# A change to a kernel

A Trainium2 kernel in raw Bass. Each change is traced through the code before it is run; then its result is given, and at the end why.

## The inputs

From the reference program:

~~~python
D_MODEL = 2048
BATCH = 1
SEQ = 256
DEPTH = 1
N_META = 16
BLOCK = 128
PAD = BLOCK - N_META
ATT_WIDTH = D_MODEL // 2
ATT_HEAD_DIM = 64
ATT_Q_HEADS = ATT_WIDTH // ATT_HEAD_DIM
ATT_KV_HEADS = 2
ATT_GROUP = ATT_Q_HEADS // ATT_KV_HEADS
ATT_KV_WIDTH = ATT_KV_HEADS * ATT_HEAD_DIM
WINDOW = 128
ROPE_THETA = 10000.0
RET_WIDTH = D_MODEL - ATT_WIDTH
RET_HEAD_DIM = 256
RET_HEADS = RET_WIDTH // RET_HEAD_DIM
MIX_WIDTH = ATT_WIDTH + RET_WIDTH
SPLITS = [ATT_WIDTH,
          ATT_WIDTH + ATT_KV_WIDTH,
          ATT_WIDTH + 2 * ATT_KV_WIDTH,
          ATT_WIDTH + 2 * ATT_KV_WIDTH + RET_WIDTH,
          ATT_WIDTH + 2 * ATT_KV_WIDTH + 2 * RET_WIDTH,
          ATT_WIDTH + 2 * ATT_KV_WIDTH + 3 * RET_WIDTH]
IN_COLS = ATT_WIDTH + 2 * ATT_KV_WIDTH + 4 * RET_WIDTH
PEER_HEADS = 8
PEER_N_KEYS = 128
PEER_N_EXPERTS = PEER_N_KEYS * PEER_N_KEYS
PEER_D_KEY = 256
PEER_HALF = PEER_D_KEY // 2
PEER_TOPK = 16
PEER_TOKEN_BLOCK = 128
LN_EPS = 1e-5
def setup_inputs(seed: int = 0) -> dict:
    key = jax.random.key(seed)
    ks = jax.random.split(key, 16)
    nrm = lambda k, shape: jax.random.normal(k, shape, jnp.float32)
    x = nrm(ks[0], (BATCH, SEQ, D_MODEL))
    meta_tokens = nrm(ks[1], (N_META, D_MODEL))
    ln_in_g = 1.0 + 0.02 * nrm(ks[2], (D_MODEL,))
    ln_in_b = 0.02 * nrm(ks[3], (D_MODEL,))
    beta = DEEPNORM_BETA
    col_scale = jnp.concatenate([
        jnp.ones((ATT_WIDTH + ATT_KV_WIDTH,), jnp.float32),
        jnp.full((ATT_KV_WIDTH,), beta, jnp.float32),
        jnp.ones((2 * RET_WIDTH,), jnp.float32),
        jnp.full((RET_WIDTH,), beta, jnp.float32),
        jnp.ones((RET_WIDTH,), jnp.float32)])
    w_in = nrm(ks[4], (DEPTH, D_MODEL, IN_COLS)) * (D_MODEL ** -0.5) * col_scale
    att_sinks = 0.5 * nrm(ks[5], (DEPTH, ATT_Q_HEADS))
    w_out = nrm(ks[6], (DEPTH, MIX_WIDTH, D_MODEL)) * (MIX_WIDTH ** -0.5) * beta
    ln_mix_g = 1.0 + 0.02 * nrm(ks[7], (DEPTH, D_MODEL))
    ln_mix_b = 0.02 * nrm(ks[8], (DEPTH, D_MODEL))
    peer_wq = nrm(ks[9], (DEPTH, D_MODEL, PEER_HEADS * PEER_D_KEY)) * (D_MODEL ** -0.5)
    peer_subkeys = nrm(ks[10], (DEPTH, PEER_HEADS, 2, PEER_N_KEYS, PEER_HALF)) * (PEER_HALF ** -0.5)
    peer_u = nrm(ks[11], (DEPTH, PEER_N_EXPERTS, D_MODEL)) * (D_MODEL ** -0.5)
    peer_v = nrm(ks[12], (DEPTH, PEER_N_EXPERTS, D_MODEL)) * beta
    ln_ffn_g = 1.0 + 0.02 * nrm(ks[13], (DEPTH, D_MODEL))
    ln_ffn_b = 0.02 * nrm(ks[14], (DEPTH, D_MODEL))
    return {"x": x, "meta_tokens": meta_tokens, "ln_in_g": ln_in_g, "ln_in_b": ln_in_b,
            "w_in": w_in, "att_sinks": att_sinks, "w_out": w_out,
            "ln_mix_g": ln_mix_g, "ln_mix_b": ln_mix_b,
            "peer_wq": peer_wq, "peer_subkeys": peer_subkeys, "peer_u": peer_u, "peer_v": peer_v,
            "ln_ffn_g": ln_ffn_g, "ln_ffn_b": ln_ffn_b}
def setup_inputs(seed=0):
    import zlib
    import numpy as np
    out = dict(_drawn_inputs(seed))
    spreads = {}
    factors = {'att_sinks': 8.0, 'ln_ffn_g': 2.779, 'ln_ffn_b': 2.788}
    for name, (base, spread) in spreads.items():
        noise = np.random.default_rng([zlib.crc32(name.encode()), seed]).standard_normal(out[name].shape)
        drawn = base * np.exp(spread * noise) if base else spread * noise
        out[name] = __import__('jax').numpy.asarray(drawn.astype(out[name].dtype))
    for name, factor in factors.items():
        out[name] = (out[name] * factor).astype(out[name].dtype)
    return out
~~~

## The kernel

This version passes the check below. Parts that the changes do not touch are left out, as marked.

~~~python
import math
from contextlib import ExitStack
import concourse.bass as bass
from concourse import mybir
F32 = mybir.dt.float32
F32R = mybir.dt.float32r
U32 = mybir.dt.uint32
ALU = mybir.AluOpType
ACT = mybir.ActivationFunctionType
AX = mybir.AxisListType
P = 128
D = 2048
KC = D // P
META = 16
TILES = 2
TOK = TILES * P
KEYS = META + TOK
GCOLS = 512
QK = 2
LOADS = KC // QK
LATE = 3 * LOADS // 4
NRAW, NSPLIT = 4, 6
AQ_HEADS, AHD = 16, 64
RET_HEADS, RHD = 4, 256
COL_AK = AQ_HEADS * AHD
COL_RET = COL_AK + 4 * AHD
LN_EPS = 1e-5
ALPHA = 2.0 ** 0.25
NEG = -1e30
NORM_TILES = (TILES, 1, TILES, TILES)
PH, TOPK, NKEY = 8, 16, 128
PICKS = PH * TOPK
PARTS = PH
SLOTS = 4
OCT = 8
TURNS = TOPK // OCT
GROUP = 4
PAIR = GROUP // 2
BANKS = 4
ROUNDS = P // (BANKS * GROUP)
FILLS = BANKS * 2
POOL_FILLS = (3, 7)
HOT_SLOTS = 3
V_RAW, V_SPLIT = 4, 2
C_ROPE_A = 0
C_ROPE_R = C_ROPE_A + 3 * 64
C_MASK = C_ROPE_R + 3 * 256
C_DECAY = C_MASK + 144 + 256
C_END = C_DECAY + RET_HEADS * 2 * TOK
def projection_groups():
    groups = [("aq", 0, 512, (0, 1)), ("aq", 512, 512, (0, 1)), ("akv", COL_AK, 256, (0, 1, 2))]
    width = RET_HEADS * RHD
    for pair in range(2):
        for n, kind in enumerate(("rq", "rk", "rv", "rg")):
            groups.append((kind, COL_RET + n * width + pair * 512, 512,
                           (0, 1) if kind in ("rq", "rg") else (0, 1, 2)))
    return groups
GROUPS = projection_groups()
def schedule():
    rope = lambda g: [("rope", g, b) for b in GROUPS[g][3]]
    copy = lambda g: [("copy", g, b) for b in GROUPS[g][3]]
    att = [(g, t) for g in range(2) for t in range(TILES)]
    s = [("ln", "in"), ("proj", 0), ("ln", "meta"), ("proj", 1)] + rope(0) + [("proj", 2)] + rope(1) + copy(2)
    s += [("proj", 3)] + rope(2) + [("proj", 4)] + rope(3) + [("attS", *att[0])]
    s += [("proj", 5)] + rope(4) + [("attO", *att[0]), ("attS", *att[1])] + copy(5)
    s += [("proj", 6), ("attO", *att[1]), ("attS", *att[2])] + copy(6)
    s += [("proj", 7), ("retS", 0), ("attO", *att[2]), ("attS", *att[3]), ("retO", 0), ("retS", 1)]
    s += [("proj", 8)] + rope(7) + [("retT", 0), ("retO", 1), ("attO", *att[3])]
    s += [("proj", 9)] + rope(8) + [("retT", 1)] + copy(9) + [("retS", 2)]
    s += [("proj", 10)] + copy(10) + [("retO", 2), ("retS", 3)]
    s += [("out", 0, 0, LATE), ("retT", 2), ("retO", 3), ("retT", 3), ("out", 0, LATE, LOADS)]
    s += [("out", g, 0, LOADS) for g in (1, 2, 3)] + [("ln", "mix")]
    for g in range(4):
        s += [("pq", g), ("subT", g)]
    s += [("ps", 0), ("ps", 1)]
    return s
SCHED = schedule()
class Plan:
    def __init__(self):
        self.unit = {}
        self.readers = []
        self.t = {}
        self.d = {}
        self.stage = {}
        self.stage_t = []
        self.t_read = []
# ... lines 87 to 90 left out
        def tile(key, engines):
            self.unit[key] = len(self.readers)
            self.readers.append(tuple(engines))
        for job in SCHED:
# ... lines 95 to 100 left out
                    tile(("proj", g, b), who)
# ... lines 102 to 108 left out
                for b in range(4):
                    tile(("ps", job[1], b), ("act",))
            n_t = {"ln": 1 if job[1] == "meta" else 4 * TILES, "rope": 1, "attO": 4, "retT": 1, "subT": 1}.get(kind, 0)
            self.t[job] = list(range(nt, nt + n_t))
            nt += n_t
            for t in self.t[job]:
                last = "dve" if kind in ("ln", "retT") else "act"
                if last == "dve":
                    self.t_split[t] = len(self.t_split)
                t_counts[last] += 1
                self.t_read.append((last, t_counts[last]))
            n_d = {"attS": 4, "attO": 1, "retS": 2, "retO": 1}.get(kind, 0)
            self.d[job] = list(range(nd, nd + n_d))
            nd += n_d
            if kind == "rope":
                self.stage[job] = len(self.stage_t)
                self.stage_t.append(self.t[job][0])
        self.freed = []
        for who in self.readers:
            now = {}
            for e in who:
                counts[e] += 1
                now[e] = counts[e]
            self.freed.append(now)
PLAN = Plan()
def build(nc, x, meta, ln_in_g, ln_in_b, w_in, sinks, w_out, ln_mix_g, ln_mix_b, wq, subkeys,
          peer_u, peer_v, ln_ffn_g, ln_ffn_b, consts, ident_c, iota_c, out):
    with ExitStack() as ctx:
        sem = lambda name: ctx.enter_context(nc.semaphore(name))
        def at(name, shape, offset, dt=F32):
            return nc.alloc_sbuf_tensor_at(name, [P] + shape, dt, offset=offset)
        small = lambda name, shape, dt=F32: ctx.enter_context(nc.sbuf_tensor(name, [P] + shape, dt))
# ... lines 141 to 153 left out
        KB = 1024
# ... lines 155 to 164 left out
        r_misc = r_tab + 4 * (C_END + 2 * GCOLS)
# ... lines 166 to 174 left out
        w_raw = at("w_raw", [NRAW, QK, GCOLS], r_raw)
        w_hi = at("w_hi", [NSPLIT, QK, GCOLS], r_split, F32R)
        w_lo = at("w_lo", [NSPLIT, QK, GCOLS], r_split + NSPLIT * QK * 4 * GCOLS, F32R)
        gb = at("gb", [2, D], r_tab)
        consts_sb = at("consts_sb", [C_END], r_tab)
        ropeA = at("ropeA", [GCOLS], r_tab + 4 * C_END)
        ropeB = at("ropeB", [GCOLS], r_tab + 4 * (C_END + GCOLS))
        xm_t = at("xm", [D], r_mix)
        xm = xm_t[0:META, :]
        pqT = at("pqT", [2 * PH, TOK], r_mix)
        skT = at("skT", [2 * PH, NKEY], r_mix + 16 * KB)
        subn = at("subn", [4, P], r_mix + 24 * KB)
        work = at("work", [8 * TOK], r_work)
        prob = work[:, :].rearrange("p (h k) -> p h k", h=8)
        qT = at("qT", [8, TOK], r_qT)
        stage = at("stage", [2, GCOLS], r_misc)
        pT = at("pT", [2, 4, P], r_misc + 4 * KB)
        kT = at("kT", [2, KEYS], r_misc + 8 * KB)
        av = at("av", [3, P], r_misc + 8 * KB + 8 * KEYS)
        sT = at("sT", [5 * P], r_misc + 8 * KB + 8 * KEYS + 12 * P)
        gated = at("gated", [TILES, RHD], r_misc + 8 * KB + 8 * KEYS + 32 * P)
        r_tail = r_rest + 4 * NKEY * TOK
        grid = at("grid", [NKEY, TOK], r_rest)
        U = [at(f"U{i}", [D], r) for i, r in enumerate((r_hT, r_hT + 8 * KB, r_tail, r_tail + 8 * KB))]
        hot = [[at(f"hot{e}{i}", [2, PAIR, P], r + 2 * KB * i) for i in range(n)]
               for e, n, r in ((0, 2, r_tail + 16 * KB), (1, HOT_SLOTS, r_tail + 8 * KB))]
        turned = at("turned", [3, P], r_tail + 20 * KB)
        square = at("square", [2, 256], r_tail + 22 * KB)
        alphaI = at("alphaI", [P], r_tail + 20 * KB + 12 * P)
        halves = at("halves", [TILES, 2, PICKS], r_stream + 16 * KB)
        dots = at("dots", [TILES * PICKS], r_hT + 16 * KB)
        v_raw = [at(f"v_raw{i}", [D], r) for i, r in enumerate((r_work, r_qT, r_tail, r_tail + 8 * KB))]
        v_hi = [at(f"v_hi{i}", [D], r, F32R) for i, r in enumerate((r_hT, r_stream))]
        v_lo = [at(f"v_lo{i}", [D], r + 8 * KB, F32R) for i, r in enumerate((r_hT, r_stream))]
        g_hi = at("g_hi", [V_SPLIT, TOK], r_tail + 16 * KB, F32R)
        g_lo = at("g_lo", [V_SPLIT, TOK], r_tail + 18 * KB, F32R)
        gb_last = at("gb_last", [2, D], r_rest)
        result = at("result", [TILES, D], r_rest + 16 * KB)
        h_saved = nc.dram_tensor("h_saved", (TOK, D), F32, kind="Internal").ap()
        def psum(name, dt=F32):
            return ctx.enter_context(nc.psum_tensor(name, [P, 512], dt))
# ... lines 216 to 229 left out
        t_full, t_hi = sem("t_full"), sem("t_hi")
# ... lines 231 to 243 left out
        def rope_tab(kind, b, n):
            half = AHD // 2 if kind[0] == "a" else RHD // 2
            o = (C_ROPE_A if kind[0] == "a" else C_ROPE_R) + b * 2 * half
            return consts_sb[0:n, o:o + half], consts_sb[0:n, o + half:o + 2 * half]
# ... lines 248 to 260 left out
        def wait_used(eng, n):
            group, q = divmod(n, LOADS)
            if q == LOADS - 1:
                eng.wait_ge(pj_full, last_unit[group] + 1)
            else:
                eng.wait_ge(w_used, group * (LOADS - 1) + q + 1)
        def lo_by(n):
            return "dve" if n >= first_out + 2 * LOADS - 2 else "pool"
        def wait_split(eng, n):
            eng.wait_ge(lo_done[lo_by(n)], sum(lo_by(m) == lo_by(n) for m in range(n + 1)))
        def split_rest(eng, n):
            cols = loads[n][2]
            eng.tensor_tensor(w_lo[:, n % NSPLIT, :, 0:cols], w_raw[:, n % NRAW, :, 0:cols],
                              w_hi[:, n % NSPLIT, :, 0:cols].bitcast(F32), ALU.subtract).then_inc(lo_done[lo_by(n)], 1)
        def wait_t_read(eng, t):
            last, count = PLAN.t_read[t]
            eng.wait_ge(t_read[last], count)
# ... lines 278 to 300 left out
        def _(sp):
# ... lines 302 to 305 left out
            sp.dma_start(ident[:, :], ident_c).then_inc(consts_in, 16)
            sp.dma_start(xm, meta).then_inc(x_in[2], 16)
            sp.dma_start(iota[:, :], iota_c).then_inc(consts_in, 16)
            sp.dma_start(sink[:, :], sinks.partition_broadcast(P)).then_inc(consts_in, 16)
            for n, (src, c0, cols, q) in enumerate(loads):
# ... lines 311 to 321 left out
                if n == first_out + LATE + NSPLIT - 1:
                    sp.wait_ge(d_full, PLAN.d[("retO", 3)][0] + 1)
                    sp.wait_ge(ret_gated, 4)
                    sp.wait_ge(saved, 32)
# ... lines 326 to 329 left out
                if n > first_wq and (n % LOADS == 0 or n == len(loads) - 1):
                    sub = (n - first_wq) // LOADS - (n % LOADS == 0)
                    if sub:
                        sp.wait_ge(t_full, PLAN.t[("subT", sub - 1)][0] + 1)
                    else:
                        sp.wait_ge(pj_full, PLAN.unit[("out", 3, 1)] + 1)
                    sp.dma_start(subn[:, :, :], subkeys[:, 4 * sub:4 * sub + 4, :]).then_inc(sub_in_q[sub], 16)
            def load_chunk(c, k):
                sp.dma_start(v_raw[k][:, :], peer_v[bass.ts(c, P), :]).then_inc(v_in[k], 16)
# ... lines 339 to 362 left out
        def _(pe):
            def unit_bank(u):
                if u >= 4:
                    for e, n in PLAN.freed[u - 4].items():
                        pe.wait_ge(pj_read[e], n)
                return pj[u % 4]
            def t_bank(t):
                if t >= 2:
                    wait_t_read(pe, t - 2)
                return tb[t % 2]
            def d_bank(d):
                if d >= 2:
                    pe.wait_ge(d_read, d - 1)
                return db[d % 2]
            def product(units, group, q0, q1, lhs, rows_of, cols, ready=None):
                for q in range(q0, q1):
                    n = group * LOADS + q
                    slot = n % NSPLIT
                    wait_split(pe, n)
                    if ready:
                        wait_t_read(pe, ready[q * QK // 4])
                    for b, u in units:
                        bank = (unit_bank(u) if q == 0 else pj[u % 4])[0:rows_of(b), 0:cols]
                        for k in range(QK):
                            kk = q * QK + k
                            hi, lo = lhs(b, kk)
                            wh, wl = w_hi[:, slot, k, 0:cols], w_lo[:, slot, k, 0:cols]
                            nc.tensor.matmul(bank, hi, wh, start=kk == 0, stop=False)
                            nc.tensor.matmul(bank, hi, wl, start=False, stop=False)
                            last = nc.tensor.matmul(bank, lo, wh, start=False, stop=kk == KC - 1)
                        if q == LOADS - 1:
                            last.then_inc(pj_full, 1)
                    if q < LOADS - 1:
                        last.then_inc(w_used, 1)
            for job in SCHED:
                kind = job[0]
                if kind == "ln" and job[1] == "meta":
                    pe.wait_ge(ln_done, 1)
                    bank = t_bank(PLAN.t[job][0])
                    for k in range(KC):
                        last = nc.tensor.matmul(bank[:, k * META:(k + 1) * META], xm[:, k * P:(k + 1) * P],
                                                ident[0:META, 0:META], start=True, stop=True)
                    last.then_inc(t_full, 1)
                elif kind == "ln":
                    if job[1] == "in":
                        pe.wait_ge(consts_in, 48)
                    for i, t in enumerate(PLAN.t[job]):
# ... lines 410 to 412 left out
                        for k in range(4):
                            kk = 4 * q + k
                            last = nc.tensor.transpose(bank[:, k * P:(k + 1) * P],
                                                       h[:, tile, kk * P:(kk + 1) * P], ident[:, :])
                        last.then_inc(t_full, 1)
                elif kind == "proj":
                    g = job[1]
                    if g == 2:
                        wait_t_read(pe, PLAN.t[("ln", "meta")][0])
                    product([(b, PLAN.unit[("proj", g, b)]) for b in GROUPS[g][3]], g, 0, LOADS,
                            lambda b, kk: [t[:, kk, spots[b][0]:spots[b][1]] for t in (hT, hT_lo)], rows, GROUPS[g][2],
                            PLAN.t[("ln", "in")][TILES - 1::TILES] if g == 0 else None)
                elif kind == "rope":
                    _, g, b = job
                    t = PLAN.t[job][0]
                    pe.wait_ge(stage_full, PLAN.stage[job] + 1)
                    bank = t_bank(t)
                    src = stage[:, PLAN.stage[job] % 2, :]
                    n = rows(b)
                    for c in range(2 if g == 2 else 4):
                        if b == 2:
                            last = nc.tensor.matmul(bank[:, c * META:(c + 1) * META], src[0:META, c * P:(c + 1) * P],
                                                    ident[0:META, 0:META], start=True, stop=True)
                        else:
                            last = nc.tensor.transpose(bank[:, c * P:(c + 1) * P], src[:, c * P:(c + 1) * P], ident[:, :])
                    last.then_inc(t_full, 1)
                elif kind == "attS":
                    _, g, tile = job
                    if (g, tile) == (0, 0):
                        wait_t_read(pe, PLAN.t[("rope", 2, 2)][0])
                    for i, d in enumerate(PLAN.d[job]):
                        bank = d_bank(d)
                        e = i % 2
# ... lines 446 to 451 left out
                elif kind == "attO":
# ... lines 453 to 457 left out
                    def pv(pair):
                        wait_t_read(pe, PLAN.t[job][pair])
                        for e in range(2):
                            o = out_bank[64 * e:64 * e + 64, pair * P:(pair + 1) * P]
                            nc.tensor.matmul(o, av[0:n0, 2 if tile == 0 else 0, 64 * g:64 * g + 64],
                                             pT[0:n0, pair % 2, 2 * e, :], start=True, stop=False)
                            last = nc.tensor.matmul(o, av[:, tile, 64 * g:64 * g + 64],
                                                    pT[:, pair % 2, 2 * e + 1, :], start=False, stop=True)
                        return last
                    for pair, t in enumerate(PLAN.t[job]):
                        bank = t_bank(t)
                        for e in range(2):
# ... lines 470 to 475 left out
                            last = nc.tensor.transpose(bank[:, (2 * e + 1) * P:(2 * e + 2) * P], src[:, n0:n0 + P], ident[:, :])
                        last.then_inc(t_full, 1)
                        if pair == 1:
                            out_bank = d_bank(PLAN.d[job][0])
# ... lines 480 to 482 left out
                elif kind == "retS":
                    hd = job[1]
                    c = 2 * (hd % 2)
                    d0, d1 = PLAN.d[job]
                    wait_t_read(pe, PLAN.t[("rope", 4 if hd < 2 else 8, 2)][0])
                    bank = d_bank(d0)
                    for k in range(2):
# ... lines 490 to 500 left out
                elif kind == "retO":
                    hd = job[1]
                    pe.wait_ge(d_read, PLAN.d[("retS", hd)][1] + 1)
                    pe.wait_ge(pj_read["act"], PLAN.freed[PLAN.unit[("proj", 5 if hd < 2 else 9, 2)]]["act"])
                    bank = d_bank(PLAN.d[job][0])
                    v = lambda b: rv[0:rows(b), b, (hd % 2) * RHD:(hd % 2 + 1) * RHD]
# ... lines 507 to 512 left out
                elif kind == "retT":
# ... lines 514 to 516 left out
                    for tile in range(TILES):
                        for c in range(2):
                            i = 2 * tile + c
                            last = nc.tensor.transpose(bank[:, i * P:(i + 1) * P], gated[:, tile, c * P:(c + 1) * P], ident[:, :])
                    last.then_inc(t_full, 1)
                elif kind == "subT":
                    q = job[1]
                    pe.wait_ge(sub_in_q[q], 16)
                    bank = t_bank(PLAN.t[job][0])
                    for c in range(4):
                        last = nc.tensor.transpose(bank[:, c * P:(c + 1) * P], subn[:, c, :], ident[:, :])
                    last.then_inc(t_full, 1)
                elif kind == "out":
                    _, g, q0, q1 = job
                    if g == 0:
                        wait_t_read(pe, PLAN.t[("retT", 1 if q0 == 0 else 3)][0])
                        pe.wait_ge(d_read, PLAN.d[("attO", 1, 1)][0] + 1)
                    product([(b, PLAN.unit[("out", g, b)]) for b in range(TILES)], len(GROUPS) + g, q0, q1,
                            lambda b, kk: [t[:, kk, b * P:(b + 1) * P] for t in (mixT, mixT_lo)], rows, GCOLS)
                elif kind == "pq":
                    g = job[1]
                    for q in range(LOADS):
                        n = (len(GROUPS) + 4 + g) * LOADS + q
                        slot = n % NSPLIT
                        wait_split(pe, n)
                        if g == 0:
                            wait_t_read(pe, PLAN.t[("ln", "mix")][TILES * (q * QK // 4) + 1])
                        for b in range(4):
                            u = PLAN.unit[("pq", g, b)]
                            bank = (unit_bank(u) if q == 0 else pj[u % 4])[:, 0:TOK]
                            for k in range(QK):
# ... lines 548 to 569 left out
            for e in ("act", "dve"):
                pe.wait_ge(t_read[e], max(n for last, n in PLAN.t_read if last == e))
            pe.wait_ge(d_read, sum(map(len, PLAN.d.values())))
            pe.wait_ge(pj_read["act"], PLAN.freed[-1]["act"])
            def seed(tile, c):
                return nc.tensor.matmul(acc[tile][c][:, :], alphaI[:, :], h[:, tile, c * 512:(c + 1) * 512],
                                        start=True, stop=False, skip_group_check=True)
            for tile in range(TILES):
# ... lines 578 to 586 left out
                with pe.Fori(0, ROUNDS) as i:
                    r = i + tile * ROUNDS
                    for b in range(BANKS):
                        pe.wait_ge(grid_read, r * BANKS + b + 1)
                        for f in range(2):
# ... lines 592 to 595 left out
                            elif g in POOL_FILLS:
                                m = POOL_FILLS.index(g)
                                pe.wait_ge(hot_full[0], i * len(POOL_FILLS) + (ROUNDS * FILLS + m + 1))
                                src = hot[0][m]
                            else:
                                m = sum(x not in POOL_FILLS for x in range(g))
                                pe.wait_ge(hot_full[1], i * (FILLS - len(POOL_FILLS)) + m + 1)
                                src = hot[1][m % HOT_SLOTS]
                            for j in range(PAIR):
# ... lines 605 to 614 left out
            def chunk(c, k):
                pe.wait_ge(v_split, c + 1)
                for tile in range(TILES):
                    cols = slice(tile * P, (tile + 1) * P)
                    for n in range(4):
                        d = slice(n * 512, (n + 1) * 512)
                        for g, v in ((g_hi, v_hi), (g_hi, v_lo), (g_lo, v_hi)):
                            last = nc.tensor.matmul(acc[tile][n][:, :], g[:, k, cols], v[k][:, d],
                                                    start=False, stop=False, skip_group_check=True)
                last.then_inc(v_used, 1)
# ... lines 625 to 628 left out
        def _(act):
            steps = [0]
            def link(ins):
                steps[0] += 1
                ins.then_inc(act_step, 1)
                act.wait_ge(act_step, steps[0])
            def norm_sqrt(n):
                act.wait_ge(norm_var, n + 1)
                sd = rstd[:, 0, 0:NORM_TILES[n]]
                nc.scalar.activation(sd, sd, ACT.Sqrt).then_inc(norm_sd, 1)
            def gate_exp(tile):
                act.wait_ge(fexp_in, (tile + 1) * PARTS)
                nc.scalar.activation(gates[:, tile, :], gates[:, tile, :], ACT.Exp).then_inc(fexp_out, 1)
            rounded = [0]
            def round_weights(until):
                for n in range(rounded[0], min(until, len(loads))):
                    act.wait_ge(raw_in[n % NRAW], 16 * (n // NRAW + 1))
                    if n >= NSPLIT:
                        wait_used(act, n - NSPLIT)
                    cols = loads[n][2]
                    nc.scalar.copy(w_hi[:, n % NSPLIT, :, 0:cols], w_raw[:, n % NRAW, :, 0:cols]).then_inc(hi_done, 1)
                    rounded[0] = n + 1
            for job in SCHED:
# ... lines 652 to 658 left out
                if kind == "ln" and job[1] == "meta":
                    t = PLAN.t[job][0]
                    act.wait_ge(t_full, t + 1)
                    nc.scalar.copy(hT[:, :, TOK:KEYS],
                                   tb[t % 2][:, 0:KC * META].rearrange("p (k n) -> p k n", k=KC)).then_inc(t_hi, 1)
                elif kind == "ln":
                    norm_sqrt(0 if job[1] == "in" else 2)
                    if job[1] == "mix":
                        act.wait_ge(pj_full, PLAN.unit[("proj", 10, 1)] + 1)
                    for i, t in enumerate(PLAN.t[job]):
                        q, tile = divmod(i, TILES)
                        act.wait_ge(t_full, t + 1)
                        nc.scalar.copy(hT[:, 4 * q:4 * q + 4, spots[tile][0]:spots[tile][1]],
                                       tb[t % 2][:, :].rearrange("p (k n) -> p k n", k=4)).then_inc(t_hi, 1)
# ... lines 673 to 676 left out
                elif kind == "rope":
# ... lines 678 to 682 left out
                    if gk == "rq" and g == 7 and b == 0:
                        act.wait_ge(d_full, PLAN.d[("retS", 1)][1] + 1)
                    act.wait_ge(t_full, t + 1)
                    n = rows(b)
                    nch = 2 if gk == "akv" else 4
                    src = tb[t % 2][:, 0:nch * n].rearrange("p (c n) -> p c n", c=nch)
                    k0, k1 = keyspots[b]
                    dst = {"aq": lambda: qT[:, 4 * g:4 * g + 4, b * P:(b + 1) * P],
                           "akv": lambda: kT[:, :, k0:k1],
                           "rq": lambda: rqT[:, :, b * P:(b + 1) * P],
                           "rk": lambda: rkT[:, :, k0:k1]}[gk]()
                    nc.scalar.copy(dst, src).then_inc(t_read["act"], 1)
                elif kind == "copy":
                    _, g, b = job
                    u = PLAN.unit[("proj", g, b)]
                    act.wait_ge(pj_full, u + 1)
                    if g == 9 and b == 0:
                        act.wait_ge(d_full, PLAN.d[("retO", 1)][0] + 1)
                    if g == 10 and b == 0:
                        act.wait_ge(ret_gated, 2)
                    n = rows(b)
                    if GROUPS[g][0] == "akv":
                        act.wait_ge(pj_read["dve"], PLAN.freed[u]["dve"])
                        nc.scalar.copy(av[0:n, b, :], pj[u % 4][0:n, P:2 * P]).then_inc(pj_read["act"], 1)
                    elif GROUPS[g][0] == "rv":
                        nc.scalar.copy(rv[0:n, b, :], pj[u % 4][0:n, :]).then_inc(pj_read["act"], 1)
                    else:
                        nc.scalar.activation(rg[:, b, :], pj[u % 4][:, :], ACT.Silu).then_inc(pj_read["act"], 1)
# ... lines 711 to 758 left out
            def turn_over(tile):
                act.wait_ge(u_free, SLOTS + (tile + 1) * PICKS)
                d = dots[:, tile * PICKS:(tile + 1) * PICKS]
                nc.scalar.activation(d, d, ACT.Gelu).then_inc(gelus, 1)
                act.wait_ge(weights_t, tile + 1)
                nc.scalar.copy(turned[:, :, :], acc[0][1][:, 0:3 * P].rearrange("p (s t) -> p s t", s=3)
                               ).then_inc(turned_ready, 1)
            def copy_grids(r, tile, first):
                for b in range(BANKS):
                    act.wait_ge(hot_used, 2 + r * FILLS + 2 * b + 2)
                    nc.scalar.copy(grid[:, :, bass.ds(first + b * GROUP, GROUP)].rearrange("p a t -> p t a"),
                                   pj[b][:, :].rearrange("p (t a) -> p t a", t=GROUP)).then_inc(grid_read, 1)
# ... lines 771 to 776 left out
            def round_rows(k, loaded, used=None):
                act.wait_ge(v_in[k], loaded * 16)
                if used is not None:
                    act.wait_ge(v_used, used)
                nc.scalar.copy(v_hi[k % V_SPLIT][:, :], v_raw[k][:, :]).then_inc(v_rounded, 1)
            def round_grid(c, k):
                nc.scalar.copy(g_hi[:, k % V_SPLIT, :], grid[:, bass.ds(c, 1), :].rearrange("p a t -> p (a t)")
                               ).then_inc(g_rounded, 1)
# ... lines 785 to 801 left out
        def link(ins):
            dve_steps[0] += 1
            ins.then_inc(dve_step, 1)
            nc.vector.wait_ge(dve_step, dve_steps[0])
        def take_lot(eng, lot_, taken, r, i):
            eng.tensor_copy(lot_[:, :, :], turned[:, :, bass.ts(i, BANKS * GROUP)]).then_inc(taken, 1)
            eng.wait_ge(taken, r + 1)
        def fill_hot(eng, lot_, rows_, f, tokens, done):
            for j in tokens:
                one = lambda s: lot_[:, s, f * PAIR + j:f * PAIR + j + 1]
                eng.tensor_scalar(rows_[:, 0, j, :], iota[:, :], one(0), None, ALU.is_equal)
                last = eng.tensor_scalar(rows_[:, 1, j, :], iota[:, :], one(1), one(2), ALU.is_equal, ALU.mult)
            if tokens[-1] == PAIR - 1:
                last.then_inc(done, 1)
        def norm_rows(number, n=P):
            tiles = slice(0, NORM_TILES[number])
            for tile in range(NORM_TILES[number]):
                last = nc.vector.bn_aggr(mv[0:n, tile, :], stats[0:n, tile, :, :].rearrange("p a b -> p (a b)"))
            link(last)
            if n < P:
                link(nc.vector.memset(rstd[:, 0, tiles], 1.0))
            nc.vector.tensor_scalar_add(rstd[0:n, 0, tiles], mv[0:n, tiles, 1], LN_EPS).then_inc(norm_var, 1)
            nc.vector.wait_ge(norm_sd, number + 1)
            link(nc.vector.reciprocal(rstd[0:n, 1, tiles], rstd[0:n, 0, tiles]))
        def norm_columns(parts, gain_bias, done):
            for dst, src, n, tile, cols in parts:
                last = nc.vector.scalar_tensor_tensor(out=dst, in0=src, scalar=mv[0:n, tile, 0:1],
                                                      in1=gain_bias[0:n, 0, cols], op0=ALU.subtract, op1=ALU.mult)
            link(last)
            for dst, src, n, tile, cols in parts:
                nc.vector.scalar_tensor_tensor(out=dst, in0=dst, scalar=rstd[0:n, 1, tile:tile + 1],
                                               in1=gain_bias[0:n, 1, cols], op0=ALU.mult, op1=ALU.add).then_inc(done, 1)
        @block.vector
        def _(dve):
# ... lines 836 to 841 left out
                def step(f):
                    for s, m in enumerate(ms):
                        last = f(s, m)
                    link(last)
# ... lines 846 to 882 left out
            def norm_gates(tile):
                dve.wait_ge(fexp_out, tile + 1)
                gv = by_pick(gates[:, tile, :])
                link(nc.vector.reduce_sum(gsum[:, 0, :], gv, AX.X))
                link(nc.vector.reciprocal(gsum[:, 1, :], gsum[:, 0, :]))
                link(nc.vector.tensor_tensor(gv, gv, gsum[:, 1, :].unsqueeze(2).to_broadcast([P, PH, TOPK]), ALU.mult))
            def rope(src, dst, heads, half, cos, sin, n, twice):
                r = lambda a: a[0:n, 0:heads * 2 * half].rearrange("p (a s c) -> p a s c", a=heads, s=2)
                bc = lambda tab: tab.unsqueeze(1).unsqueeze(1).to_broadcast([n, heads, 2, half])
                a, b = r(ropeA), r(ropeB)
                s4 = src.rearrange("p (a s c) -> p a s c", a=heads, s=2)
                nc.vector.tensor_tensor(a, s4, bc(cos), ALU.mult)
                ins = nc.vector.tensor_tensor(b, s4, bc(sin), ALU.mult)
                ins.then_inc(pj_read["dve"], 1)
                return a, b
            def ln_rest(t, part, src):
                dve.wait_ge(t_hi, PLAN.t_split[t] + 1)
                nc.vector.tensor_tensor(hT_lo[part], src, hT[part].bitcast(F32), ALU.subtract).then_inc(t_read["dve"], 1)
            split = [0]
            def split_weights(until):
                for n in range(split[0], min(until, len(loads))):
                    if lo_by(n) == "dve":
                        dve.wait_ge(hi_done, n + 1)
                        split_rest(nc.vector, n)
                    split[0] = n + 1
            for job in SCHED:
# ... lines 909 to 929 left out
                    def rests(q):
                        for tile in range(TILES):
                            t = PLAN.t[job][TILES * q + tile]
                            part = (slice(None), slice(4 * q, 4 * q + 4), slice(*spots[tile]))
                            ln_rest(t, part, tb[t % 2][:, :].rearrange("p (k n) -> p k n", k=4))
# ... lines 935 to 941 left out
                    if job[1] == "in":
                        dve.wait_ge(x_in[2], 16)
                        for c in range(4):
                            last = nc.vector.bn_stats(stats[0:META, 0, c, :], xm[:, c * 512:(c + 1) * 512])
                        link(last)
                        norm_rows(1, META)
                        norm_columns([(xm, xm, META, 0, slice(None))], gb, ln_done)
                elif kind == "retT":
                    t = PLAN.t[job][0]
                    part = (slice(None), slice(8 + 2 * job[1], 10 + 2 * job[1]), slice(None))
                    dve.wait_ge(t_hi, PLAN.t_split[t] + 1)
                    nc.vector.tensor_tensor(mixT_lo[part].rearrange("p c (t n) -> p t c n", t=2),
                                            tb[t % 2][:, :].rearrange("p (t c n) -> p t c n", t=2, c=2),
                                            mixT[part].bitcast(F32).rearrange("p c (t n) -> p t c n", t=2),
                                            ALU.subtract).then_inc(t_read["dve"], 1)
                elif kind == "rope":
                    _, g, b = job
                    gk = GROUPS[g][0]
                    u = PLAN.unit[("proj", g, b)]
                    n = rows(b)
                    half = AHD // 2 if gk[0] == "a" else RHD // 2
                    heads = {"aq": 8, "akv": 2, "rq": 2, "rk": 2}[gk]
                    cos, sin = rope_tab(gk, b, n)
                    if g == 0 and b == 0:
                        dve.wait_ge(tables_in, 16)
                    dve.wait_ge(pj_full, u + 1)
                    a, bb = rope(pj[u % 4][0:n, 0:heads * 2 * half], None, heads, half, cos, sin, n, gk == "akv")
                    dve.wait_ge(pj_read["dve"], PLAN.freed[u]["dve"])
                    s = PLAN.stage[job]
                    if s >= 2:
                        dve.wait_ge(t_full, PLAN.stage_t[s - 2] + 1)
                    st = stage[0:n, s % 2, :]
                    if gk == "akv":
                        o = st[:, 0:2 * P].rearrange("p (a t s c) -> p a t s c", a=2, t=2, s=2)
                        for copy in range(2):
                            nc.vector.tensor_tensor(o[:, :, copy, 0, :], a[:, :, 0, :], bb[:, :, 1, :], ALU.subtract)
                            last = nc.vector.tensor_tensor(o[:, :, copy, 1, :], a[:, :, 1, :], bb[:, :, 0, :], ALU.add)
                    else:
                        o = st.rearrange("p (a s c) -> p a s c", a=heads, s=2)
                        nc.vector.tensor_tensor(o[:, :, 0, :], a[:, :, 0, :], bb[:, :, 1, :], ALU.subtract)
                        last = nc.vector.tensor_tensor(o[:, :, 1, :], a[:, :, 1, :], bb[:, :, 0, :], ALU.add)
                    last.then_inc(stage_full, 1)
                    dve.wait_ge(stage_full, s + 1)
                elif kind == "attS":
                    _, g, tile = job
                    n = 2 * g + tile
                    nk = nkeys[tile]
                    if n == 0:
                        dve.wait_ge(consts_in, 48)
                    if n:
                        before = ("attO", (n - 1) // 2, (n - 1) % 2)
                        dve.wait_ge(t_full, PLAN.t[before][3] + 1)
                    for i, d in enumerate(PLAN.d[job]):
                        dve.wait_ge(d_full, d + 1)
# ... lines 996 to 1022 left out
                elif kind == "retS":
                    hd = job[1]
                    d0, d1 = PLAN.d[job]
                    if hd:
                        dve.wait_ge(d_full, PLAN.d[("retO", hd - 1)][0] + 1)
                    dve.wait_ge(d_full, d0 + 1)
                    nc.vector.tensor_tensor(sT[:, 0:TOK], db[d0 % 2][:, 0:TOK], decay[:, hd, 0, :], ALU.mult)
# ... lines 1030 to 1034 left out
                elif kind == "retO":
# ... lines 1036 to 1038 left out
                    if hd:
                        dve.wait_ge(t_full, PLAN.t[("retT", hd - 1)][0] + 1)
                    bank = db[d % 2][:, :].rearrange("p (t e) -> p t e", t=2)
                    for tile in range(TILES):
# ... lines 1043 to 1055 left out
                    dve.wait_ge(d_read, d + 1)
                    dve.wait_ge(pj_read["act"], PLAN.freed[PLAN.unit[("proj", 6 if hd < 2 else 10, 1)]]["act"])
                    nc.vector.tensor_tensor(gated[:, :, :], gated[:, :, :],
                                            rg[:, :, (hd % 2) * RHD:(hd % 2 + 1) * RHD], ALU.mult).then_inc(ret_gated, 1)
                elif kind == "out" and job[3] == LOADS:
                    g = job[1]
# ... lines 1062 to 1097 left out
            with dve.Fori(0, ROUNDS) as i:
                take_lot(nc.vector, lot[1], lot_taken[1], i, i)
                for m, f in enumerate(mine):
                    before = mine[m - HOT_SLOTS] if m >= HOT_SLOTS else mine[m - HOT_SLOTS + len(mine)] - FILLS
                    dve.wait_ge(hot_used, i * FILLS + (2 + ROUNDS * FILLS + before + 1))
                    fill_hot(nc.vector, lot[1], hot[1][m % HOT_SLOTS], f, range(PAIR), hot_full[1])
                dve.wait_ge(hot_full[1], (i + 1) * len(mine))
            def split_chunk(c, k):
                dve.wait_ge(v_rounded, c + 1)
                nc.vector.tensor_tensor(v_lo[k % V_SPLIT][:, :], v_raw[k][:, :], v_hi[k % V_SPLIT][:, :].bitcast(F32),
                                        ALU.subtract)
                dve.wait_ge(g_rounded, c + 1)
                nc.vector.tensor_tensor(g_lo[:, k % V_SPLIT, :], grid[:, bass.ds(c, 1), :].rearrange("p a t -> p (a t)"),
                                        g_hi[:, k % V_SPLIT, :].bitcast(F32), ALU.subtract).then_inc(v_split, 1)
# ... lines 1112 to 1126 left out
        def _(pool):
            for n in range(len(loads)):
                if lo_by(n) == "pool":
                    pool.wait_ge(hi_done, n + 1)
                    split_rest(nc.gpsimd, n)
            pool.wait_ge(pj_full, len(PLAN.freed))
            nc.gpsimd.engine_nop().then_inc(u_free, SLOTS)
            nc.gpsimd.engine_nop().then_inc(hot_used, 2)
            nc.gpsimd.engine_nop().then_inc(grid_read, BANKS)
            ids_flat = ids[:, :, :].rearrange("p t n -> p (t n)")
            def gather(n, turn, k):
                pool.wait_ge(u_free, n * OCT + k + 1)
                nc.gpsimd.sem_inc(slot_seen, 1)
                nc.gpsimd.indirect_dma_start(
                    out=U[k % SLOTS][:, :], out_offset=None, in_=peer_u,
                    in_offset=bass.IndirectOffsetOnAxis(ap=idq[:, turn, k:k + 1], axis=0)
                ).then_inc(u_in[k % SLOTS], 16)
            for tile in range(TILES):
                with pool.Fori(0, PARTS) as i:
                    part = i + tile * PARTS
                    pool.wait_ge(picks_ready, part + 1)
                    for turn in range(TURNS):
                        n = part * TURNS + turn
                        nc.gpsimd.tensor_copy(idq[:, turn, :], ids_flat[:, bass.ts(n, OCT)]).then_inc(ids_staged, 1)
                        pool.wait_ge(ids_staged, n + 1)
                        for k in range(OCT):
# ... lines 1153 to 1174 left out
def constants():
# ... lines 1176 to 1198 left out
    return c, np.eye(P, dtype=f), np.tile(np.arange(P, dtype=f), (P, 1))
def kernel(x, meta_tokens, ln_in_g, ln_in_b, w_in, att_sinks, w_out, ln_mix_g, ln_mix_b,
# ... lines 1201 to 1217 left out
    for name, value in given.items():
        arrays["in_" + name] = a = np.ascontiguousarray(value)
        args.append(nc.dram_tensor("in_" + name, a.shape, mybir.dt.from_np(a.dtype), kind="ExternalInput").ap())
    out = nc.dram_tensor("layer_out", (TOK, D), F32, kind="ExternalOutput").ap()
# ... lines 1222 to 1225 left out
~~~

## The check

Each version is built for the chip and then run in the instruction-level simulator with its race detector on. The run must end, and the outputs must be finite and agree with the reference within bounds. A version can fail by a data race, a semaphore race, a deadlock, NaN or inf, wrong values, a read of memory that it has not written, or a refusal by the build. The simulator fills memory that was never written with NaN and refuses most reads of bytes that still belong to an earlier tile.

## Change 1, to the kernel above

~~~diff
--- before.py
+++ after.py
@@ -20,6 +20,7 @@
 LOADS = KC // QK
 LATE = 3 * LOADS // 4
 NRAW, NSPLIT = 4, 6
+STAGES = 3
 AQ_HEADS, AHD = 16, 64
 RET_HEADS, RHD = 4, 256
 COL_AK = AQ_HEADS * AHD
@@ -62,13 +63,14 @@
     att = [(g, t) for g in range(2) for t in range(TILES)]
     s = [("ln", "in"), ("proj", 0), ("ln", "meta"), ("proj", 1)] + rope(0) + [("proj", 2)] + rope(1) + copy(2)
     s += [("proj", 3)] + rope(2) + [("proj", 4)] + rope(3) + [("attS", *att[0])]
-    s += [("proj", 5)] + rope(4) + [("attO", *att[0]), ("attS", *att[1])] + copy(5)
-    s += [("proj", 6), ("attO", *att[1]), ("attS", *att[2])] + copy(6)
-    s += [("proj", 7), ("retS", 0), ("attO", *att[2]), ("attS", *att[3]), ("retO", 0), ("retS", 1)]
-    s += [("proj", 8)] + rope(7) + [("retT", 0), ("retO", 1), ("attO", *att[3])]
+    s += [("proj", 5)] + copy(5) + rope(4) + [("attO", *att[0]), ("attS", *att[1])]
+    s += [("proj", 6)] + copy(6) + [("attO", *att[1]), ("attS", *att[2])]
+    s += [("proj", 7), ("retS", 0), ("attO", *att[2]), ("retO", 0), ("attS", *att[3])]
+    s += [("proj", 8), ("retS", 1)] + rope(7) + [("retT", 0), ("attO", *att[3]), ("retO", 1)]
     s += [("proj", 9)] + rope(8) + [("retT", 1)] + copy(9) + [("retS", 2)]
-    s += [("proj", 10)] + copy(10) + [("retO", 2), ("retS", 3)]
-    s += [("out", 0, 0, LATE), ("retT", 2), ("retO", 3), ("retT", 3), ("out", 0, LATE, LOADS)]
+    s += [("proj", 10)] + copy(10) + [("retO", 2)]
+    s += [("out", 0, 0, 2), ("retS", 3), ("retT", 2), ("out", 0, 2, 4), ("retO", 3), ("out", 0, 4, LATE)]
+    s += [("retT", 3), ("out", 0, LATE, LOADS)]
     s += [("out", g, 0, LOADS) for g in (1, 2, 3)] + [("ln", "mix")]
     for g in range(4):
         s += [("pq", g), ("subT", g)]
@@ -187,12 +189,12 @@
         work = at("work", [8 * TOK], r_work)
         prob = work[:, :].rearrange("p (h k) -> p h k", h=8)
         qT = at("qT", [8, TOK], r_qT)
-        stage = at("stage", [2, GCOLS], r_misc)
-        pT = at("pT", [2, 4, P], r_misc + 4 * KB)
-        kT = at("kT", [2, KEYS], r_misc + 8 * KB)
-        av = at("av", [3, P], r_misc + 8 * KB + 8 * KEYS)
-        sT = at("sT", [5 * P], r_misc + 8 * KB + 8 * KEYS + 12 * P)
-        gated = at("gated", [TILES, RHD], r_misc + 8 * KB + 8 * KEYS + 32 * P)
+        stage = at("stage", [STAGES, GCOLS], r_misc)
+        pT = at("pT", [2, 4, P], r_misc + 6 * KB)
+        kT = at("kT", [2, KEYS], r_misc + 10 * KB)
+        av = at("av", [3, P], r_misc + 10 * KB + 8 * KEYS)
+        sT = at("sT", [5 * P], r_misc + 10 * KB + 8 * KEYS + 12 * P)
+        gated = at("gated", [TILES, RHD], r_misc + 10 * KB + 8 * KEYS + 32 * P)
         r_tail = r_rest + 4 * NKEY * TOK
         grid = at("grid", [NKEY, TOK], r_rest)
         U = [at(f"U{i}", [D], r) for i, r in enumerate((r_hT, r_hT + 8 * KB, r_tail, r_tail + 8 * KB))]
@@ -427,7 +429,7 @@
                     t = PLAN.t[job][0]
                     pe.wait_ge(stage_full, PLAN.stage[job] + 1)
                     bank = t_bank(t)
-                    src = stage[:, PLAN.stage[job] % 2, :]
+                    src = stage[:, PLAN.stage[job] % STAGES, :]
                     n = rows(b)
                     for c in range(2 if g == 2 else 4):
                         if b == 2:
@@ -529,7 +531,7 @@
                 elif kind == "out":
                     _, g, q0, q1 = job
                     if g == 0:
-                        wait_t_read(pe, PLAN.t[("retT", 1 if q0 == 0 else 3)][0])
+                        wait_t_read(pe, PLAN.t[("retT", 3 if q0 == LATE else 1)][0])
                         pe.wait_ge(d_read, PLAN.d[("attO", 1, 1)][0] + 1)
                     product([(b, PLAN.unit[("out", g, b)]) for b in range(TILES)], len(GROUPS) + g, q0, q1,
                             lambda b, kk: [t[:, kk, b * P:(b + 1) * P] for t in (mixT, mixT_lo)], rows, GCOLS)
@@ -968,9 +970,9 @@
                     a, bb = rope(pj[u % 4][0:n, 0:heads * 2 * half], None, heads, half, cos, sin, n, gk == "akv")
                     dve.wait_ge(pj_read["dve"], PLAN.freed[u]["dve"])
                     s = PLAN.stage[job]
-                    if s >= 2:
-                        dve.wait_ge(t_full, PLAN.stage_t[s - 2] + 1)
-                    st = stage[0:n, s % 2, :]
+                    if s >= STAGES:
+                        dve.wait_ge(t_full, PLAN.stage_t[s - STAGES] + 1)
+                    st = stage[0:n, s % STAGES, :]
                     if gk == "akv":
                         o = st[:, 0:2 * P].rearrange("p (a t s c) -> p a t s c", a=2, t=2, s=2)
                         for copy in range(2):
~~~

### Trace

1. The hunks, in order.
 - A constant `STAGES = 3` is added.
 - `schedule()` is reordered. `copy(5)` now precedes `rope(4)`, and `copy(6)` precedes `attO(0,1)`. `retO 0` precedes `attS(1,1)`. `retS 1` moves from before `proj 8` to after it. `attO(1,1)` precedes `retO 1`. `retS 3` moves into `out 0`, which is cut at q = 2, 4, LATE. This touches the order on PE, ACT and DVE, and the numbering of d.
 - SBUF layout: `stage` grows from 2 to 3 slots of 2 KiB, and `pT`, `kT`, `av`, `sT` and `gated` shift by 2 KiB.
 - PE rope: the slot index becomes `% STAGES`.
 - PE out: the `retT` wait now selects 3 only when `q0 == LATE`.
 - DVE rope: the reuse wait uses `s - STAGES`, and the slot is `s % STAGES`.

2. Stage ring. Does every slot reuse have a wait? Rope stages number 0,1 (g0), 2,3 (g1), 4,5,6 (g2), 7,8 (g3), 9,10,11 (g4), 12,13 (g7), 14,15,16 (g8). First trips 0 to 2 need no wait. For s = 3, DVE waits `t_full >= stage_t[0] + 1`, and slot 0 was read by exactly that transpose. For s = 10, slot 1, it waits for stage 7, also slot 1. For s = 16, slot 1, it waits for stage 13, slot 1. PE reads `PLAN.stage[job] % STAGES`, the same slot. Closed by `dve.wait_ge(t_full, PLAN.stage_t[s - STAGES] + 1)`.

3. Layout. `stage` has 3 * 512 * 4 = 6 KiB, and `pT` starts at 6 KiB and is 2 * 4 * 128 * 4 = 4 KiB, so `kT` at 10 KiB is clear of it. `kT` is 2 * 272 * 4 = 8 * KEYS bytes, `av` is 12 * P, and `sT` is 20 * P, ending at 32 * P where `gated` begins. The block ends at 10240 + 2176 + 4096 + 2048 = 18560 bytes past `r_misc`, where it ended at 16512. Its base `r_misc` rests on left-out lines, so the total cannot be formed.

4. Out split. Are mixT chunks ready? `out(0,0,2)` and `out(0,2,4)` read kk 0 to 7, the attention half, covered by the `d_read` wait on `attO(1,1)`. `out(0,4,6)` reads kk 8 to 11, written by `retT` 0 and 1 (`8 + 2 * job[1]`), and waits on `retT 1`. `out(0,6,8)` reads kk 12 to 15 and waits on `retT 3`. With LOADS = 8, LATE is 6. The start flag is only at kk = 0, and the jobs between use `db` and `tb` banks, so the accumulation in `pj` is not cleared. Closed.

5. `gated` and `sT` under the new order. `retO 3` on DVE waits for `t_full` of `retT 2`, which PE issues before `retO 3`. `retS 3` waits for `d_full` of `retO 2`, issued earlier. `rope(7)` b0 on ACT waits for `d_full` of `retS 1`, and PE issues `retS 1` before `rope(7)`. These name transfers that precede in PE order.

6. Projection banks need the unit numbers. Units per group follow `GROUPS[g][3]`: g0 0-1, g1 2-3, g2 4-6, g3 7-8, g4 9-11, g5 12-14, g6 15-16, g7 17-18, g8 19-21, g9 22-24, g10 25-26. Before taking unit u, PE waits for `PLAN.freed[u - 4]`.
 - Rope groups are read from `pj` by DVE (`ins.then_inc(pj_read["dve"], 1)`), and rv and rg by ACT. Both engines still visit their own groups in ascending order, so the counts still match the units.

7. Does `proj 5` still find its banks? Units 12, 13, 14 need units 8, 9, 10. These are `rope(3)` b1 and `rope(4)` b0, b1 on DVE. Before `rope(4)`, DVE has `attS(0,0)`, which PE issues before `proj 5`. For s = 9 and 10, DVE waits only for stages 6 and 7, transposed already. ACT's early `copy(5)` waits on PE's `proj 5`, which needs nothing of ACT's later `rope(4)`. No cycle.

8. `proj 6` takes units 15, 16 and needs 11 (DVE, `rope(4)` b2) and 12 (ACT, `copy(5)`). At s = 11, DVE waits for stage 8, already transposed. `proj 7` needs 13 and 14, from ACT's `copy(5)`. Both close.

9. `proj 8` takes units 19, 20, 21 and needs 15, 16 and 17. Units 15 and 16 come from ACT's `copy(6)`, which now runs earlier. Unit 17 is `("proj", 7, 0)`, read by DVE in `("rope", 7, 0)`. At q = 0, b = 2, `unit_bank(21)` therefore does `pe.wait_ge(pj_read["dve"], ...)` for the count that only `rope(7)` b0 gives. Where is that in DVE's order?
 - New DVE order after `attO(1,0)`: `retO 0`, `attS(1,1)`, `retS 1`, then `rope 7`.
 - `retS 1` on DVE starts with `dve.wait_ge(d_full, PLAN.d[("retO", 0)][0] + 1)`, which passes, then `dve.wait_ge(d_full, d0 + 1)` with d0 the first bank of `retS 1`.
 - PE fills that bank in its own `retS 1`, which the new schedule places after `("proj", 8)`.

10. The cycle is tested against ways out.
 - Could earlier increments meet the wait? `pj_read["dve"]` is incremented once per DVE-read unit in `rope`, and `freed[17]` is the cumulative count that includes unit 17. The units before it give one less, so no.
 - Could PE skip ahead? `product` calls `unit_bank` for b = 2 at q = 0, and `retS 1` follows the whole `proj 8` in the same PE stream. The queue's reorder window moves only LDWEIGHTS, while matmuls stay in program order, as the Trainium skill's TensorE page states; a semaphore wait in the stream is not passed either.
 - Could DVE reach `rope 7` first? Its loop is `for job in SCHED`, with `retS 1` ahead of `rope 7`, and a DVE wait blocks everything after it.
 - In the old schedule `retS 1` stood before `proj 8`. PE had filled its banks by then, and DVE could move on to `rope(7)` b0 while PE ran `proj 8`. The move removes that.
 So PE waits for DVE's `rope(7)` b0, DVE waits for PE's `retS 1`, and neither wait depends on timing.

11. Remaining places, briefly. `proj 9` needs units 18, 19, 20 from `rope(7)` b1 and `rope(8)` b0, b1. Before the two of `rope(8)` DVE has `retT 0`, `attO(1,1)` and `retO 1`, all issued by PE before `proj 9`. `proj 10` needs 21 and 22, from `rope(8)` b2 and `copy(9)`, both open to it. Only `proj 8` has the fault.

12. Weighing. The stage ring, the shifted buffers among themselves and the out split hold. Whether the 2 KiB growth fits stays open. The PE/DVE cycle at `proj 8` unit 21 is certain on every schedule, so the forecast is that the kernel stops there.

Verdict before the run: it deadlocks (chance of passing: 3 in 100).

### Result

The version deadlocked.

~~~text
DeadlockException: Deadlock detected!
simulate(): machine quiescent with 58 timeline(s) still parked — deadlock:
  core 0 I-1913: parked on SemWait { wait: SyncWait { sync_type: semaphore, id: 117, ant_name: Some("pj_read_dve"), wait_mode: sem_ge_imm, wait_value: Some(13), wait_reg: None }, receive_overhead_ns: 29 }
  core 0 I-1931: parked on Dev
~~~

## Trying a fix

Step 9 found this fault: `pj_read_dve` at 13 is `freed[17]`, twelve reads from the earlier rope groups plus `rope(7)` b0, the count `unit_bank(21)` awaits. The message is cut at I-1931. The repair must issue PE's `retS 1` before `proj 8`; only its place changes.

~~~diff
--- before.py
+++ after.py
@@ -66,6 +66,6 @@
     s += [("proj", 5)] + copy(5) + rope(4) + [("attO", *att[0]), ("attS", *att[1])]
     s += [("proj", 6)] + copy(6) + [("attO", *att[1]), ("attS", *att[2])]
-    s += [("proj", 7), ("retS", 0), ("attO", *att[2]), ("retO", 0), ("attS", *att[3])]
-    s += [("proj", 8), ("retS", 1)] + rope(7) + [("retT", 0), ("attO", *att[3]), ("retO", 1)]
+    s += [("proj", 7), ("retS", 0), ("attO", *att[2]), ("retO", 0), ("attS", *att[3]), ("retS", 1)]
+    s += [("proj", 8)] + rope(7) + [("retT", 0), ("attO", *att[3]), ("retO", 1)]
     s += [("proj", 9)] + rope(8) + [("retT", 1)] + copy(9) + [("retS", 2)]
     s += [("proj", 10)] + copy(10) + [("retO", 2)]
~~~

PE now fills both banks of `retS 1` before `proj 8`, so DVE can reach `rope(7)` b0 and give count 13. `PLAN` renumbers from the same list, and `retS 1` still follows `retO 0`. Units 22 to 28 find readers that PE's earlier work lets proceed. The risks are the room for the 2 KiB growth and left-out waits around the moved `attO`, `retO` and cut `out` jobs. Passing is more likely than not. Chance of passing: 77 in 100.

The patched version passed the check.

The run confirms that with `retS 1` back before `proj 8` the kernel ends and agrees; it was not run on a chip. The message shows in full only the wait for `pj_read_dve`; DVE's wait in `retS 1` is not legible in it and comes from the code, and the pass bears it out, since only the place of `retS 1` differs. This cures the fault. It gives up one move of the change: PE again does `retS 1` before `proj 8`. "The repair must issue PE's `retS 1` before `proj 8`" is too strong: `rope(7)` placed ahead of `retS 1` would also free unit 17, though no run tested that.

## Why change 1 failed

The deciding rule comes from the code: PE, ACT and DVE each walk `SCHED` in order, and a wait blocks everything behind it on its engine. In the original, `retS 1` stood before `proj 8`, so the same `unit_bank` lines passed. A chip would hang too: the Trainium skill names unsatisfiable semaphore waits as a cause of hangs.

The trace in hindsight. The forecast was right, by the real cause. Steps 9 and 10 decided it, and they hold. Recounts agree: 17 rope stages, 18560 bytes against 16512, units 19 to 21 in `proj 8`, and "one less" is 12 against the message's 13. The assignment of unit 17 to DVE rested partly on left-out lines of `__init__`; the value 13 supports it. Step 3 left open whether the 2 KiB growth fits; the patched version keeps that growth, so its pass settles the doubt for the check.

To carry over. When a job is moved across a projection in a schedule that several engines share, take each unit that the projection opens, find the reader of unit u - 4, and check that nothing ahead of that reader on its own engine waits, directly or through another engine, for a job now behind the projection on PE.
